# A change to a kernel

A Trainium2 kernel in Tile. Each change is traced through the code before it is run; then its result is given, and at the end why.

## The inputs

From the reference program:

~~~python
D_MODEL = 1024
BATCH = 1
SEQ = 256
DEPTH = 2
GLA_HEADS = 4
GLA_VW = D_MODEL // 2
GLA_DV = GLA_VW // GLA_HEADS
GLA_KW = GLA_VW // 2
GLA_DK = GLA_KW // GLA_HEADS
GLA_LORA = 16
GLA_TAU = 16.0
GLA_CHUNK = 64
RWKV_W = D_MODEL - GLA_VW
RWKV_HEAD = 64
RWKV_HEADS = RWKV_W // RWKV_HEAD
RWKV_W_LORA = 32
RWKV_A_LORA = 32
RWKV_G_LORA = 96
RWKV_LNX_EPS = 64e-5
ATT_HEADS = 8
ATT_HEAD = D_MODEL // ATT_HEADS
IDX_HEADS = 8
IDX_DIM = 64
TOPK_MAX = 256
Q_BLOCK = 128
ROPE_THETA = 10000.0
NEG = -1e30
PEER_HEADS = 8
PEER_DKEY = 128
PEER_NKEYS = 128
PEER_N_EXPERTS = PEER_NKEYS * PEER_NKEYS
PEER_TOPK = 16
PEER_TOKEN_BLOCK = 128
DN_ALPHA = (2 * DEPTH) ** 0.25
DN_BETA = (8 * DEPTH) ** -0.25
LN_EPS = 1e-5
N_EVEN = (DEPTH + 1) // 2
N_ODD = DEPTH // 2
GLA_SPLITS = (GLA_KW, GLA_KW, GLA_VW, GLA_VW, GLA_LORA)
RWKV_SPLITS = (RWKV_W, RWKV_W, RWKV_W, RWKV_W_LORA, RWKV_A_LORA, RWKV_G_LORA)
GLA_IN = sum(GLA_SPLITS)
RWKV_IN = sum(RWKV_SPLITS)
F32 = jnp.float32
def setup_inputs(seed: int = 0) -> dict:
    key = jax.random.key(seed)
    ks = iter(jax.random.split(key, 32))
    def nrm(shape, scale):
        return jax.random.normal(next(ks), shape, F32) * scale
    E, O, L, D = N_EVEN, N_ODD, DEPTH, D_MODEL
    return {
        'x': nrm((BATCH, SEQ, D), 1.0),
        'even_w_in': nrm((E, D, EVEN_IN), D ** -0.5),
        'gla_a_w2': nrm((E, GLA_LORA, GLA_KW), GLA_LORA ** -0.5),
        'gla_a_b': nrm((E, GLA_KW), 0.1),
        'gla_norm_g': 1.0 + nrm((E, GLA_DV), 0.05),
        'rwkv_mu': jax.random.uniform(next(ks), (E, RWKV_IN), F32, 0.0, 1.0),
        'rwkv_w0': jax.random.uniform(next(ks), (E, RWKV_W), F32, -6.5, -1.5),
        'rwkv_w2': nrm((E, RWKV_W_LORA, RWKV_W), 0.1 * RWKV_W_LORA ** -0.5),
        'rwkv_a0': nrm((E, RWKV_W), 0.1),
        'rwkv_a2': nrm((E, RWKV_A_LORA, RWKV_W), 0.5 * RWKV_A_LORA ** -0.5),
        'rwkv_g2': nrm((E, RWKV_G_LORA, RWKV_W), 2.0 * RWKV_G_LORA ** -0.5),
        'rwkv_k_k': 0.85 + nrm((E, RWKV_W), 0.05),
        'rwkv_k_a': 1.0 + nrm((E, RWKV_W), 0.05),
        'rwkv_r_k': nrm((E, RWKV_HEADS, RWKV_HEAD), 0.1),
        'rwkv_lnx_g': 1.0 + nrm((E, RWKV_W), 0.05),
        'rwkv_lnx_b': nrm((E, RWKV_W), 0.02),
        'even_w_out': nrm((E, D, D), DN_BETA * D ** -0.5),
        'odd_w_in': nrm((O, D, ODD_IN), D ** -0.5),
        'odd_w_out': nrm((O, D, D), DN_BETA * D ** -0.5),
        'mix_ln_g': 1.0 + nrm((L, D), 0.05),
        'mix_ln_b': nrm((L, D), 0.02),
        'peer_w_q': nrm((L, D, PEER_HEADS * PEER_DKEY), D ** -0.5),
        'peer_sub_keys': nrm((L, PEER_HEADS, 2, PEER_NKEYS, PEER_DKEY // 2), (PEER_DKEY // 2) ** -0.5),
        'peer_u': nrm((L, PEER_N_EXPERTS, D), D ** -0.5),
        'peer_v': nrm((L, PEER_N_EXPERTS, D), DN_BETA * PEER_HEADS ** -0.5),
        'ffn_ln_g': 1.0 + nrm((L, D), 0.05),
        'ffn_ln_b': nrm((L, D), 0.02),
    }
def setup_inputs(seed=0):
    import zlib
    import numpy as np
    out = dict(_drawn_inputs(seed))
    spreads = {}
    factors = {'gla_a_b': 4.795,
     'gla_norm_g': 4.148,
     'rwkv_w2': 8.0,
     'rwkv_a0': 3.375,
     'rwkv_k_k': 3.316,
     'rwkv_k_a': 2.895,
     'rwkv_lnx_g': 3.068,
     'rwkv_lnx_b': 5.055}
    for name, (base, spread) in spreads.items():
        noise = np.random.default_rng([zlib.crc32(name.encode()), seed]).standard_normal(out[name].shape)
        drawn = base * np.exp(spread * noise) if base else spread * noise
        out[name] = __import__('jax').numpy.asarray(drawn.astype(out[name].dtype))
    for name, factor in factors.items():
        out[name] = (out[name] * factor).astype(out[name].dtype)
    return out
~~~

## The kernel

This version passes the check below. Parts that the changes do not touch are left out, as marked.

~~~python
import math
from contextlib import ExitStack
import numpy as np
import concourse.bass as bass
import concourse.tile as tile
from concourse import mybir
from concourse._compat import with_exitstack
F32 = mybir.dt.float32
F32R = mybir.dt.float32r
U32 = mybir.dt.uint32
I32 = mybir.dt.int32
BF16 = mybir.dt.bfloat16
F16 = mybir.dt.float16
AF = mybir.ActivationFunctionType
OP = mybir.AluOpType
AX = mybir.AxisListType
PSUM = bass.MemoryType.PSUM
P = 128
T = 256
D = 1024
NE = 16384
HP = 8
SQ2 = math.sqrt(2.0)
KAPPA = math.exp(-0.5)
NEG = -1e30
MARK = -3e38
LN_EPS = 1e-5
LNX_EPS = 64e-5
CAND = ((0, 2, 16), (2, 2, 8), (4, 4, 4), (8, 8, 1))
NC = sum(na * nb for _, na, nb in CAND)
RATE = 1.65
GATE = 2.0 ** 15
TAIL = 8
HELD = 6
AHEAD = 84
CUT = 72
START = 50
PC = {}
def _cols():
    n = 0
    for name, w in (("w0", 4), ("a0", 4), ("kk", 4), ("ka", 4), ("rk", 4), ("lg", 4), ("lb", 4), ("mu", 14),
                    ("ab", 2), ("gn", 1)):
        PC[name] = n
        n += w
    return n
NPC = _cols()
MC = 1344 + T + 3 * P
DC = 4 * P + 6 * T
def ap(t, offset, dims):
    return bass.AP(tensor=t.tensor, offset=t.offset + offset, ap=dims)
class Core:
    def __init__(self, ctx, tc, a, stop):
        self.tc, self.nc, self.a, self.stop = tc, tc.nc, a, stop
        self.last = False
        pool = lambda name, bufs, **k: ctx.enter_context(tc.tile_pool(name=name, bufs=bufs, **k))
        self.const = pool("const", 1)
        self.raw = pool("raw", 3)
        self.hl = pool("hl", 3)
        self.xp = pool("xp", 1)
        self.small = pool("small", 2)
        self.acc_ps = pool("acc", 4, space=PSUM)
        self.w_ps = pool("wps", 4, space=PSUM)
        self.dram = pool("dram", 1, space=bass.MemoryType.DRAM)
    def load_raw(self, src):
        t = self.raw.tile([P, 1024], F32, name="raw")
        self.nc.sync.dma_start(t, src)
        return t
    def col_tile(self, w, i):
        return ap(w, i * P * 1024, [[1024, P], [1, 1024]])
    def row_tile(self, w, i):
        return ap(w, i * P * D, [[D, P], [1, D]])
    def split(self, src, h=None, l=None):
        raw = self.load_raw(src)
        if h is None:
            h = self.hl.tile([P, 1024], F32R, name="wh")
            l = self.hl.tile([P, 1024], F32R, name="wl")
        self.nc.scalar.copy(h, raw)
        self.nc.vector.tensor_sub(l, raw, h.bitcast(F32))
        return h, l
    def tiles(self, src, w, n):
        for i in range(n):
            yield self.split(src(w, i))
    def proj(self, out, h, l, xh, xl):
        mm = self.nc.tensor.matmul
        for k in range(8):
            s = slice(k * P, (k + 1) * P)
            mm(out, h[:, s], xh[:, k], start=k == 0, stop=False)
            mm(out, h[:, s], xl[:, k], start=False, stop=False)
            mm(out, l[:, s], xh[:, k], start=False, stop=k == 7)
    def accum(self, acc, ch, cl, vh, vl, first, last, tbs=(0, 1), dhs=(0, 1)):
        mm = self.nc.tensor.matmul
        for tb in tbs:
            c = slice(tb * P, (tb + 1) * P)
            for n, (x, y) in enumerate(((ch, vh), (ch, vl), (cl, vh))):
                for dh in dhs:
                    mm(acc[tb * 2 + dh], x[:, c], y[:, dh * 512:(dh + 1) * 512],
                       start=first and n == 0, stop=last and n == 2)
    def wps(self):
        return self.w_ps.tile([P, 512], F32, name="wps")
    def aps(self):
        return self.acc_ps.tile([P, 512], F32, name="acc")
    def accs(self):
        return [self.aps() for _ in range(4)]
    def consts(self):
        nc, a = self.nc, self.a
        c = self.const.tile([P, 3 * P + 16], F32, name="cst")
        nc.sync.dma_start(c, a["cst"])
        self.ident = c[:, 0:P]
        self.iota = self.const.tile([P, P, 4], F16, name="iota")
        nc.gpsimd.tensor_copy(self.iota, c[:, P:2 * P].unsqueeze(2).to_broadcast([P, P, 4]))
        self.ones = c[:, 2 * P:3 * P]
        self.iota16 = self.const.tile([P, 16, 16], BF16, name="iota16")
        nc.gpsimd.tensor_copy(self.iota16, c[:, 3 * P:3 * P + 16].unsqueeze(2).to_broadcast([P, 16, 16]))
        e = self.const.tile([P, 2], F32, name="eps")
        nc.vector.memset(e[:, 0:1], LN_EPS)
        nc.vector.memset(e[:, 1:2], LNX_EPS)
        self.eps = e
    def load_x(self):
        self.x = self.xp.tile([P, 2, D], F32, name="x")
        for tb in range(2):
            self.nc.sync.dma_start(self.x[:, tb], ap(self.a["x"], tb * P * D, [[D, P], [1, D]]))
            self.transpose_x(tb)
    def transpose_x(self, tb):
        nc = self.nc
        if tb == 0:
            self.xh = self.xp.tile([P, 8, T], F32R, name="xh")
            self.xl = self.xp.tile([P, 8, T], F32R, name="xl")
        for g in range(2):
            p = self.wps()
            for k in range(4):
                nc.tensor.transpose(p[:, k * P:(k + 1) * P],
                                    self.x[:, tb, (g * 4 + k) * P:(g * 4 + k + 1) * P], self.ident)
            o = (slice(None), slice(g * 4, g * 4 + 4), slice(tb * P, (tb + 1) * P))
            pv = p.rearrange("p (k t) -> p k t", k=4)
            nc.scalar.copy(self.xh[o], pv)
            nc.vector.tensor_sub(self.xl[o], pv, self.xh[o].bitcast(F32))
    def load_ln(self, row, dst):
        self.nc.sync.dma_start(dst, ap(self.a["ln"], row * 2 * D, [[0, P], [1, 2 * D]]))
        self.gb = dst
    def finish(self, acc, tb):
        V, S = self.nc.vector, self.nc.scalar
        x = self.x[:, tb]
        st = self.small.tile([P, 12], F32, name="st")
        ag = self.small.tile([P, 4], F32, name="ag")
        for dh in range(2):
            s = slice(dh * 512, (dh + 1) * 512)
            V.scalar_tensor_tensor(x[:, s], x[:, s], SQ2, acc[tb * 2 + dh], op0=OP.mult, op1=OP.add)
            V.bn_stats(st[:, dh * 6:dh * 6 + 6], x[:, s])
        V.bn_aggr(ag[:, 0:2], st)
        S.activation(ag[:, 2:3], ag[:, 1:2], AF.Sqrt, bias=self.eps[:, 0:1], scale=1.0)
        for dh in range(2):
            s = slice(dh * 512, (dh + 1) * 512)
            V.scalar_tensor_tensor(x[:, s], x[:, s], ag[:, 0:1], self.gb[:, s], op0=OP.subtract, op1=OP.mult)
            if dh == 0:
                V.reciprocal(ag[:, 3:4], ag[:, 2:3])
            V.scalar_tensor_tensor(x[:, s], x[:, s], ag[:, 3:4], self.gb[:, D:][:, s], op0=OP.mult, op1=OP.add)
            if self.last:
                self.nc.sync.dma_start(ap(self.out, tb * P * D + dh * 512, [[D, P], [1, 512]]), x[:, s])
        if not self.last:
            self.transpose_x(tb)
    def tail(self, acc, work, fresh):
        n = len(work)
        for tb in range(2):
            for dhs in ((0,), (1,)) if tb else ((0, 1),):
                for k, t in enumerate(work):
                    self.accum(acc, *t, fresh and k == 0, k == n - 1, (tb,), dhs)
            self.finish(acc, tb)
    def out_proj(self, layer, ct, held):
        acc = self.accs()
        w = self.a["wout"][layer]
        n = 8 - len(held)
        for k, (h, l) in enumerate(self.tiles(self.row_tile, w, n)):
            self.accum(acc, *ct[k], h, l, k == 0, False)
        self.tail(acc, [(*ct[k], *self.split(self.row_tile(w, k), *held[k - n])) for k in range(n, 8)], n == 0)
    def peer(self, layer):
        nc, a = self.nc, self.a
        V = nc.vector
        with ExitStack() as ctx:
            cp = ctx.enter_context(self.tc.tile_pool(name="cbuf", bufs=1))
            pk = ctx.enter_context(self.tc.tile_pool(name="pk", bufs=1))
            Ca, Cb = (cp.tile([P, n, T], F32, name=name) for name, n in (("Ca", CUT), ("Cb", P - CUT)))
            C = lambda i: Ca[:, i:i + 2] if i < CUT else Cb[:, i - CUT:i - CUT + 2]
            flat = [c.rearrange("p i t -> p (i t)") for c in (Ca, Cb)]
            space = [[0, START * T, CUT * T], [1, 0, (P - CUT) * T]]
            def scratch(n, dt=F32):
                w = n // 2 if dt == BF16 else n
                r = next(r for r in space if r[2] - r[1] >= w)
                s = flat[r[0]][:, r[1]:r[1] + w]
                r[1] += w
                return s if dt == F32 else s.bitcast(dt)
            skw = self.load_raw(ap(a["subk"], layer * P * 1024, [[1024, P], [1, 1024]]))
            sk = scratch(2048).rearrange("p (h c n) -> p h c n", h=8, c=2)
            nc.gpsimd.memset(sk, 0.0)
            for c in range(2):
                r = slice(c * 64, c * 64 + 64)
                nc.gpsimd.tensor_copy(sk[r, :, c], skw[r].rearrange("p (h n) -> p h n", h=8))
            qT = scratch(8 * T).rearrange("p (h t) -> p h t", h=8)
            wq = ap(a["wq"], layer * D * D, [[1, D * D]])
            for j, (h, l) in enumerate(self.tiles(self.col_tile, wq, 8)):
# ... lines 200 to 202 left out
                if j % 2:
                    nc.scalar.copy(qT[:, j - 1:j + 1].rearrange("p h t -> p (h t)"), p)
            picks = pk.tile([P, 4, T], F16, name="picks")
            state = {"k": 0, "m": 0}
            def background():
                for tb in range(2):
                    yield from self.route(tb, qT, sk, scratch, picks)
                for t4 in range(0, T, 4):
                    self.gates(pk, Ca, Cb, picks, t4, state["k"])
                    state["m"] = t4 + 4
                    yield 2.1
            work = background()
            budget = 0.0
            u = ap(a["u"], layer * NE * D, [[1, NE * D]])
            for i, (h, l) in enumerate(self.tiles(self.col_tile, u, P)):
# ... lines 218 to 220 left out
                if i % 2:
                    m = state["m"]
                    pv = p.rearrange("p (i t) -> p i t", i=2)
                    c = C(i - 1)
                    if m < T:
                        nc.scalar.activation(c[:, :, m:], pv[:, :, m:], AF.Gelu)
                    if m:
                        tmp = pk.tile([P, 2, T], F32, name="ge")
                        nc.scalar.activation(tmp[:, :, :m], pv[:, :, :m], AF.Gelu)
                        V.tensor_mul(c[:, :, :m], c[:, :, :m], tmp[:, :, :m])
                    state["k"] = i + 1
                budget += RATE
                while budget > 0 and work is not None:
                    n = next(work, None)
                    if n is None:
                        work = None
                    else:
                        budget -= n
            for _ in work or ():
                pass
            acc = self.accs()
            v = ap(a["v"], layer * NE * D, [[1, NE * D]])
            held, tail = [], []
            spare = None
            for i in range(P):
                if i >= P - TAIL:
                    h, l = held[i - P + TAIL]
                else:
                    h, l = self.split(self.row_tile(v, i))
                if i == AHEAD:
                    self.load_ln(2 * layer + 1, flat[1][:, 0:2 * D])
                    spare = cp.tile([P, CUT * T], F32R, name="spare", tag="Ca")
# ... lines 253 to 256 left out
                if i % 2 == 0:
                    if i < P - 4:
                        ch = pk.tile([P, 2, T], F32R, name="ch", tag="ohA", bufs=2)
                        cl = pk.tile([P, 2, T], F32R, name="cl", tag="ohB", bufs=2)
                    else:
                        ch, cl = (spare[:, o + n * 2 * T:o + (n + 1) * 2 * T].rearrange("p (i t) -> p i t", i=2)
                                  for n in range(2))
                        o += 4 * T
                    nc.scalar.copy(ch, C(i))
                    V.tensor_sub(cl, C(i), ch.bitcast(F32))
                if i < P - TAIL:
# ... lines 268 to 271 left out
    def gates(self, pk, Ca, Cb, picks, t4, k):
        nc = self.nc
        V = nc.vector
        p = self.aps()
        B = pk.tile([P, P, 4], F16, name="ohB", bufs=2)
        A = pk.tile([P, 2, P, 4], F16, name="ohA", bufs=2)
        bc = lambda n: picks[:, n, t4:t4 + 4].unsqueeze(1).to_broadcast([P, P, 4])
        V.tensor_tensor(B, self.iota, bc(1), op=OP.is_equal)
# ... lines 280 to 293 left out
    def route(self, tb, qT, sk, scratch, picks):
        nc = self.nc
        V = nc.vector
        ts = slice(tb * P, (tb + 1) * P)
# ... lines 298 to 341 left out
        V.tensor_scalar(q, pos, 8, None, op0=OP.bitwise_and)
        V.tensor_add(q, q, pos)
        V.tensor_scalar(m, pos, 32, None, op0=OP.is_ge)
        V.copy_predicated(fl, m, q)
        q, m = u(), u()
        V.tensor_scalar(q, pos, 12, None, op0=OP.bitwise_and)
        V.tensor_scalar(q, q, 3, 16, op0=OP.mult, op1=OP.add)
        V.tensor_add(q, q, pos)
        V.tensor_scalar(m, pos, 48, None, op0=OP.is_ge)
        V.copy_predicated(fl, m, q)
        q, m = u(), u()
        V.tensor_scalar(q, pos, 16, 896, op0=OP.mult, op1=OP.subtract)
        V.tensor_scalar(m, pos, 64, None, op0=OP.is_ge)
# ... lines 355 to 391 left out
    def even(self):
        nc, a = self.nc, self.a
        V, S, mm = nc.vector, nc.scalar, nc.tensor.matmul
# ... lines 395 to 397 left out
        with ExitStack() as ctx:
            mp = ctx.enter_context(self.tc.tile_pool(name="ev", bufs=1))
            tile = lambda name, *shape, **k: mp.tile([P, *shape], F32, name=name, **k)
# ... lines 401 to 415 left out
            self.bits = mp.tile([P, 3, P], I32, name="bits")
# ... lines 417 to 427 left out
            def project():
                h, l = first.pop(0) if first else next(stream)
                p = self.aps()
                self.proj(p[:, :T], h, l, self.xh, self.xl)
                return p
            def shifted(n, dst):
                for j in range(4 if n else 2):
                    i = j + (0, 2, 6, 10)[n]
                    p = project()
                    S.activation(dst[:, j], p[:, :T], AF.Copy, scale=omu[:, i:i + 1])
                    V.scalar_tensor_tensor(dst[:, j, 1:], p[:, :T - 1], col("mu", i), dst[:, j, 1:], op0=OP.mult,
                                           op1=OP.add)
# ... lines 440 to 494 left out
            def pairs(dst, src, w, bits):
                for c in range(2):
                    for n4 in range(0, 8, 4):
                        p = self.wps()
                        for n in range(4):
                            j, hh = divmod(n4 + n, 2)
                            mm(p[:, n * P:(n + 1) * P], src[:, 2 * j + c, hh], ar[:, 2 * j + c, w], start=True, stop=True)
                        V.tensor_tensor(dst[c][:, n4:n4 + 4].bitcast(U32), p.rearrange("p (n t) -> p n t", n=4).bitcast(U32),
                                        self.bits[:, bits].bitcast(U32).unsqueeze(1).to_broadcast([P, 4, P]),
                                        op=OP.bitwise_and)
# ... lines 505 to 549 left out
            rh, rl = (mp.tile([P, 4, T], F32R, name=n, tag=t) for n, t in (("rh", "v"), ("rl", "cs")))
            self.wkv(mp, (Lb, Rb, Lk, Rk), Tn, Tt, ar, vT, kT, bT, dsc, g, bon, rh, rl)
            gq, gk, gg = tile("gq", 2, T), tile("gk", 2, T), tile("gg", 4, T)
            GL = tile("GL", 1792, tag="lw")
# ... lines 554 to 565 left out
            def gate():
                for j in range(4):
                    S.copy(gg[:, j], project()[:, :T])
            ct = self.gla(mp, gq, gk, gvT, GL[:, 1024:].rearrange("p (j n e) -> p j n e", j=2, n=3), gate, gg, z, col)
            self.load_ln(0, tile("gb", 2 * D, tag="bh"))
            held = [tuple(mp.tile([P, D], F32R, name="held", tag=n) for n in t) for t in (
                ("ep", "gg"), ("Tn0", "Tn1"), ("Lk0", "Lk1"), ("k2", "lw"))]
            self.out_proj(0, [(rh[:, j], rl[:, j]) for j in range(4)] + ct, held)
    def inv_norm(self, r, sq, sums, sel, eps, scale=1.0):
        nc = self.nc
        V, S, mm = nc.vector, nc.scalar, nc.tensor.matmul
        N = sq.shape[-1]
# ... lines 578 to 583 left out
        else:
            S.activation(r, p[:, :N], AF.Sqrt, bias=eps, scale=scale)
        V.reciprocal(r, r)
        out = []
        per = 512 // N
        for j in range(4):
            if j % per == 0:
                out.append(self.wps())
            mm(out[-1][:, (j % per) * N:(j % per + 1) * N], sel[:, j], r, start=True, stop=True)
        return out
    def wkv(self, pp, L, Tn, Tt, ar, vT, kT, bT, dsc, g, bon, rh, rl):
        nc = self.nc
        V, S, mm = nc.vector, nc.scalar, nc.tensor.matmul
        f = lambda t: t.rearrange("p n t -> p (n t)")
        bc = lambda m, n: m.unsqueeze(1).to_broadcast([P, n, P])
        x4 = lambda name, *shape: pp.tile([P, *shape], F32, name=name, tag="x4", bufs=4)
        LbT, RbT, LkT, RkT = L
        groups = [(c, n4) for c in range(2) for n4 in (0, 4)]
        def product(l, r, c, n4):
            p = self.wps()
            for n in range(4):
                mm(p[:, n * P:(n + 1) * P], l(c, n4, n), r(c, n4, n), start=True, stop=True)
            return p
        lb, tn, tt = (lambda c, n4, n, t=t: t[c][:, n4 + n] for t in (LbT, Tn, Tt))
# ... lines 608 to 613 left out
        for c, n4 in groups:
            s4 = slice(n4, n4 + 4)
            p, q = product(tt, xx, c, n4), product(xx, tt, c, n4)
            V.tensor_add(f(Tn[c][:, s4]), f(Tn[c][:, s4]), p)
            V.tensor_add(f(Tt[c][:, s4]), f(Tt[c][:, s4]), q)
        for c, n4 in groups:
            p = product(lb, tn, c, n4)
            xs[c, n4] = x4("x", 4, P)
            S.copy(f(xs[c, n4]), p)
        for c, n4 in groups:
            s4 = slice(n4, n4 + 4)
            p, q = product(xx, tt, c, n4), self.wps()
            pv, qv = (t.rearrange("p (n t) -> p n t", n=n) for t, n in ((p, 4), (q, 8)))
            for n in range(4):
                mm(qv[0:64, n], Tt[c][:, n4 + n, 0:64], xs[c, n4][:, n, 0:64], start=True, stop=True)
            for b in range(0, P, 64):
                S.copy(Tt[c][b:b + 32, s4, b + 32:b + 64], pv[b:b + 32, :, b + 32:b + 64])
            V.tensor_copy(Tn[c][32:64, s4, 0:32], qv[32:64, 0:4, 0:32])
        for c in range(2):
            p = self.wps()
            pv = p.rearrange("p (n t) -> p n t", n=8)
            for n in range(8):
                mm(pv[64:, n], LbT[c][:, n, 64:], Tn[c][:, n, 0:64], start=True, stop=True)
            x = x4("x", 8, 64)
            nc.gpsimd.memset(x[0:64], 0.0)
            S.copy(x[64:], pv[64:])
            p = self.wps()
            pv = p.rearrange("p (n t) -> p n t", n=8)
            for n in range(8):
                mm(pv[0:64, n], x[:, n], Tt[c][:, n, 64:], start=True, stop=True)
            V.tensor_copy(Tt[c][0:64, :, 64:], pv[0:64])
        self.dump("Tt", Tt[0])
        S0 = pp.tile([P, 4, P], F32, name="S0", tag="ths")
        nc.gpsimd.memset(S0, 0.0)
        heads = [(j, hh, 2 * j + hh, slice(hh * 64, hh * 64 + 64), slice(j * P + hh * 64, j * P + hh * 64 + 64))
                 for j in range(4) for hh in range(2)]
        def columns(dst, left, right, more=()):
            for n4 in range(0, 8, 4):
                p = self.wps()
                for n in range(4):
                    j = (n4 + n) // 2
                    o = p[:, n * P:(n + 1) * P]
                    mm(o, left[:, n4 + n], right[:, j * P:(j + 1) * P], start=True, stop=not more)
                    for l, r in more:
                        mm(o, l(j), r(j), start=False, stop=True)
                for hh in range(2):
                    op = V.tensor_copy if hh else S.copy
                    op(dst.rearrange("p (j h i) -> p j h i", j=4, h=2)[:, n4 // 2:n4 // 2 + 2, hh],
                       p.rearrange("p (j h i) -> p j h i", j=2, h=2)[:, :, hh, hh * 64:hh * 64 + 64])
        for c in range(2):
            tc_ = slice(c * P, (c + 1) * P)
            rhs, sa = x4("rhs", 512), x4("sa", 512)
            columns(rhs, LkT[c], vT[:, c],
                    [(lambda j: ar[:, 2 * j + c, 0], lambda j: S0[:, j])] if c else ())
            columns(sa, Tt[c], rhs)
            if c == 0:
                p = self.wps()
                for j in range(4):
                    e = slice(j * P, (j + 1) * P)
                    mm(p[:, e], kT[:, e], vT[:, c, e], start=True, stop=False)
                    mm(p[:, e], bT[:, e], sa[:, e], start=False, stop=True)
                for hh in range(2):
                    h = slice(hh * 64, hh * 64 + 64)
                    V.tensor_mul(S0[h, :, h], p.rearrange("p (j i) -> p j i", j=4)[h, :, h],
                                 dsc[h].unsqueeze(2).to_broadcast([64, 4, 64]))
            p = self.wps()
            o = [p[:, j * P:(j + 1) * P] for j in range(4)]
            for j, hh, n, h, e in heads:
                mm(o[j][h], vT[:, c, e], RkT[c][:, n], start=j == 0, stop=False, skip_group_check=True)
            if c:
                for j in range(4):
                    mm(o[j], S0[:, j], ar[:, 2 * j + c, 1], start=False, stop=False, skip_group_check=True)
            for j, hh, n, h, e in heads:
                mm(o[j][h], sa[:, e], RbT[c][:, n], start=False, stop=j == 3, skip_group_check=True)
            yc = x4("yc", 4, P)
            S.copy(yc, p.rearrange("p (j t) -> p j t", j=4))
            sq = x4("sq", 4, P)
            S.activation(sq, yc, AF.Square)
            rs = self.inv_norm(pp.tile([P, P], F32, name="rn"), sq, self.bsum, self.bsel, self.eps[:, 1:2], 1.0 / 64)[0]
            V.tensor_mul(yc, yc, rs.rearrange("p (j t) -> p j t", j=4))
            V.tensor_mul(yc, yc, g[:, :, tc_])
            V.tensor_add(yc, yc, bon[:, :, tc_])
            S.copy(rh[:, :, tc_], yc)
            V.tensor_sub(rl[:, :, tc_], yc, rh[:, :, tc_].bitcast(F32))
            self.dump("y%d" % c, yc)
    def gla(self, mp, gq, gk, gvT, St, gate, gg, z, col):
        nc = self.nc
        V, S, mm = nc.vector, nc.scalar, nc.tensor.matmul
        fl = lambda t: t.rearrange("p j t -> p (j t)")
        G = mp.tile([P, 2048], F32, name="G", tag="kh")
        e, ki = (G[:, o:o + 2 * T].rearrange("p (j t) -> p j t", j=2) for o in (1024, 1536))
        V.scalar_tensor_tensor(fl(e), fl(z), -1.0, fl(z), op0=OP.mult, op1=OP.max)
        S.activation(fl(e), fl(e), AF.Exp, scale=-1.0)
        S.activation(fl(e), fl(e), AF.Ln, bias=self.ones[:, 0:1], scale=1.0)
        V.scalar_tensor_tensor(fl(z), fl(z), 0.0, fl(e), op0=OP.min, op1=OP.subtract)
        b = mp.tile([P, 2, 4, 64], F32, name="b", tag="wagl")
        bf = b.rearrange("p j n t -> p (j n t)")
        for j in range(2):
            V.tensor_tensor_scan(b[:, j].rearrange("p n t -> p (n t)"), self.reset[:, 0:T], z[:, j], 0.0,
                                 op0=OP.mult, op1=OP.add)
        qi = mp.tile([P, 2, 2, T], F32, name="qi", tag="ep")
        nc.gpsimd.memset(qi, 0.0)
        dec = mp.tile([P, 2, 4], F32, name="dec")
        v4 = lambda t: t.rearrange("p j (n t) -> p j n t", n=4)
        S.activation(fl(e), bf, AF.Exp, scale=1.0 / 16)
        for hh in range(2):
            h = slice(hh * 64, hh * 64 + 64)
            V.scalar_tensor_tensor(qi[h, :, hh], gq[h], 0.125, e[h], op0=OP.mult, op1=OP.mult)
        S.activation(fl(ki), bf, AF.Exp, scale=-1.0 / 16)
        V.tensor_mul(fl(ki), fl(ki), fl(gk))
        ko = e
        bl = b[:, :, :, 63]
        S.activation(dec, bl, AF.Exp, scale=1.0 / 16)
        for j in range(2):
            V.tensor_sub(v4(ko)[:, j], bl[:, j].unsqueeze(2).to_broadcast([P, 4, 64]), b[:, j])
        S.activation(fl(ko), fl(ko), AF.Exp, scale=1.0 / 16)
        V.tensor_mul(fl(ko), fl(ko), fl(gk))
        koT = mp.tile([P, 4, T], F32, name="koT", tag="k2")
        nc.gpsimd.memset(koT, 0.0)
        p = self.aps()
        for c in range(2):
            for j in range(2):
                nc.tensor.transpose(p[:, c * T + j * P:c * T + (j + 1) * P], ko[:, j, c * P:(c + 1) * P], self.ident)
        for hh in range(2):
            h = slice(hh * 64, hh * 64 + 64)
            S.copy(koT[h, hh::2], p.rearrange("p (c d) -> p c d", c=2)[h])
        AT = G[:, 0:1024].rearrange("p (n t) -> p n t", n=8)
        for c in range(2):
            p = self.aps()
            for j in range(2):
                mm(p[:, j * T:(j + 1) * T], ki[:, j, c * P:(c + 1) * P], qi[:, j, :, c * P:(c + 1) * P],
                   start=True, stop=True)
            V.tensor_tensor(AT[:, c * 4:c * 4 + 4].bitcast(U32), p.rearrange("p (n t) -> p n t", n=4).bitcast(U32),
                            self.bits[:, 2].bitcast(U32).unsqueeze(1).to_broadcast([P, 4, P]), op=OP.bitwise_and)
        for n in range(3):
            for j in range(2):
                p = self.aps()
                for hh in range(2):
                    h, hd = slice(hh * 64, hh * 64 + 64), 2 * j + hh
                    mm(p[h, :P], koT[:, n, hd * 64:(hd + 1) * 64], gvT[:, n // 2, hd * P:(hd + 1) * P],
                       start=True, stop=True)
                if n == 0:
                    S.copy(St[:, j, 0], p[:, :P])
                else:
                    V.scalar_tensor_tensor(St[:, j, n], St[:, j, n - 1], dec[:, j, n:n + 1], p[:, :P], op0=OP.mult,
                                           op1=OP.add)
        o = [ki, e]
        sq = G[:, 0:1024].rearrange("p (n t) -> p n t", n=4)
        for hd in range(4):
            j, hh = divmod(hd, 2)
            p = self.aps()
            for c in range(2):
                mm(p[:, c * P:(c + 1) * P], gvT[:, c, hd * P:(hd + 1) * P], AT[:, c * 4 + hd], start=c == 0,
                   stop=False, skip_group_check=True)
            for n in range(1, 4):
                mm(p[:, n * 64:(n + 1) * 64], St[:, j, n - 1], qi[:, j, hh, n * 64:(n + 1) * 64], start=False,
                   stop=n == 3, skip_group_check=True)
            S.copy(o[j][:, hh], p[:, :T])
        gate()
        cth = self.xp.tile([P, 8, T], F32R, name="xh")
        ctl = self.xp.tile([P, 8, T], F32R, name="xl")
        for j in range(2):
            S.activation(fl(sq[:, 2 * j:2 * j + 2]), fl(o[j]), AF.Square)
        rs = self.inv_norm(z[:, 0], sq, self.osum, self.osel, self.eps[:, 0:1], 1.0 / P)
        S.activation(fl(sq), fl(gg), AF.Tanh, scale=0.5)
        V.tensor_scalar(fl(sq), fl(sq), 0.5, 0.5, op0=OP.mult, op1=OP.add)
        V.tensor_mul(fl(sq), fl(sq), fl(gg))
        for j in range(2):
            js = slice(2 * j, 2 * j + 2)
            V.scalar_tensor_tensor(fl(o[j]), fl(o[j]), col("gn", 0), fl(sq[:, js]), op0=OP.mult, op1=OP.mult)
            V.tensor_mul(fl(o[j]), fl(o[j]), rs[j])
            S.copy(cth[:, js], o[j])
            V.tensor_sub(ctl[:, js], o[j], cth[:, js].bitcast(F32))
        return [(cth[:, j], ctl[:, j]) for j in range(4)]
    def dsa(self):
        nc, a = self.nc, self.a
        V, S, mm = nc.vector, nc.scalar, nc.tensor.matmul
        scale = 128 ** -0.5
        with ExitStack() as ctx:
            mp = ctx.enter_context(self.tc.tile_pool(name="ds", bufs=1))
            tmp = ctx.enter_context(self.tc.tile_pool(name="dst", bufs=2))
            dc = mp.tile([P, DC], F32, name="dcst")
            nc.sync.dma_start(dc, a["dcst"])
            perm = [dc[:, n * P:(n + 1) * P] for n in range(4)]
            o = 4 * P
            rope = [(dc[:, o + 2 * n * T:o + (2 * n + 1) * T], dc[:, o + (2 * n + 1) * T:o + (2 * n + 2) * T])
                    for n in range(2)]
            causf = [dc[:, o + (4 + n) * T:o + (5 + n) * T] for n in range(2)]
            causal = [t.bitcast(U32) for t in causf]
            wi = mp.tile([P, 2, 8], F32, name="wi")
            ki = mp.tile([P, T], F32, name="ki")
            kz = mp.tile([P, 2, T], F32, name="kz")
            nc.gpsimd.memset(kz, 0.0)
            qi = mp.tile([P, 4, T], F32, name="qi")
            k = mp.tile([P, T], F32, name="k")
            q = mp.tile([P, 8, T], F32, name="q")
            vn = mp.tile([P, 2, P], F32, name="vn")
            madd = mp.tile([P, 2, T], F32, name="madd")
            dest = [(ki, 1, 2)] + [(qi[:, j], 1, 1) for j in range(4)] + [(k, 0, 0), None] + \
                [(q[:, j], 0, 0) for j in range(8)]
            work = self.indexer(tmp, mp, qi, kz, wi, causal, causf, madd)
            for j, (h, l) in enumerate(self.tiles(self.col_tile, a["win1"], 15)):
                p = self.aps()
                self.proj(p[:, :T], h, l, self.xh, self.xl)
                x = tmp.tile([P, T], F32, name="x")
                S.copy(x, p[:, :T])
                if dest[j] is None:
                    p = self.wps()
                    for b in range(2):
                        nc.tensor.transpose(p[:, b * P:(b + 1) * P], x[:, b * P:(b + 1) * P], self.ident)
                    S.copy(vn.rearrange("p b d -> p (b d)"), p[:, :T])
                    continue
                d, w, n = dest[j]
                c, sn = rope[w]
                p = self.wps()
                mm(p[:, :T], perm[n], x, start=True, stop=True)
                y = tmp.tile([P, T], F32, name="y")
                V.tensor_mul(y, p[:, :T], sn)
                if j == 0:
                    p = self.wps()
                    mm(p[:, :T], perm[3], x, start=True, stop=True)
                    V.tensor_mul(d, p[:, :T], c)
                    for hh in range(2):
                        r = slice(hh * 64, hh * 64 + 64)
                        V.tensor_add(kz[r, hh], d[r], y[r])
                    p = self.wps()
                    for b in range(2):
                        nc.tensor.transpose(p[:, b * P:(b + 1) * P], x[:, b * P:(b + 1) * P], self.ident)
                    S.activation(wi, p[:, :T].rearrange("p (b c) -> p b c", b=2)[:, :, 64:72], AF.Copy,
                                 scale=8 ** -0.5 * 64 ** -0.5)
                else:
                    nc.gpsimd.tensor_mul(x, x, c)
                    V.tensor_add(d, x, y)
                if j >= 6:
                    for _ in range(6):
                        next(work, None)
            for _ in work:
                pass
            cth = mp.tile([P, 8, T], F32R, name="cth")
            ctl = mp.tile([P, 8, T], F32R, name="ctl")
            self.load_ln(2, mp.tile([P, 2 * D], F32, name="gb"))
            held = [mp.tile([P, 2 * D], F32R, name="held", tag="dcst" if n == HELD else f"held{n}") for n in range(HELD + 1)]
            held = [(t[:, 0:D], t[:, D:]) for t in held] + [(None, None)] * (7 - HELD)
            for tb in range(2):
                W = (tb + 1) * P
                ts = slice(tb * P, (tb + 1) * P)
                pr = mp.tile([P, 8, T], F32, name="pr", bufs=2)
                st = mp.tile([P, 3, 8], F32, name="st", bufs=2)
                for h in range(0, 8, 2):
                    p = self.wps()
                    pv = p.rearrange("p (h s) -> p h s", h=2)[:, :, :W]
                    for i in range(2):
                        mm(pv[:, i], q[:, h + i, ts], k[:, :W], start=True, stop=True)
                    V.scalar_tensor_tensor(pr[:, h:h + 2, :W], pv, scale,
                                           madd[:, tb, :W].unsqueeze(1).to_broadcast([P, 2, W]), op0=OP.mult, op1=OP.add)
                V.tensor_reduce(st[:, 0], pr[:, :, :W], axis=AX.X, op=OP.max, negate=True)
                for h in range(8):
                    S.activation(pr[:, h, :W], pr[:, h, :W], AF.Exp, bias=st[:, 0, h:h + 1], scale=1.0,
                                 accum_out=st[:, 1, h:h + 1])
                V.reciprocal(st[:, 2], st[:, 1])
                pT = mp.tile([P, 2, 8, P], F32, name="pT", bufs=2)
                for h in range(8):
                    V.tensor_scalar(pr[:, h, :W], pr[:, h, :W], st[:, 2, h:h + 1], None, op0=OP.mult)
                for sb in range(tb + 1):
                    for h4 in range(0, 8, 4):
                        p = self.wps()
                        for h in range(4):
                            nc.tensor.transpose(p[:, h * P:(h + 1) * P], pr[:, h4 + h, sb * P:(sb + 1) * P], self.ident)
                        S.copy(pT[:, sb, h4:h4 + 4].rearrange("p h t -> p (h t)"), p)
                for h4 in range(0, 8, 4):
                    p = self.wps()
                    for sb in range(tb + 1):
                        mm(p, vn[:, sb], pT[:, sb, h4:h4 + 4].rearrange("p h t -> p (h t)"), start=sb == 0, stop=sb == tb)
                    pv = p.rearrange("p (h t) -> p h t", h=4)
                    S.copy(cth[:, h4:h4 + 4, ts], pv)
                    V.tensor_sub(ctl[:, h4:h4 + 4, ts], pv, cth[:, h4:h4 + 4, ts].bitcast(F32))
            self.out_proj(1, [(cth[:, j], ctl[:, j]) for j in range(8)], held)
    def indexer(self, tmp, mp, qi, kz, wi, causal, causf, madd):
        nc = self.nc
        V, S, mm = nc.vector, nc.scalar, nc.tensor.matmul
        for tb in range(2):
            W = (tb + 1) * P
            ts = slice(tb * P, (tb + 1) * P)
            sc = mp.tile([P, T], F32, name="sc", bufs=2)
            for j in range(4):
                p = self.wps()
                pv = p.rearrange("p (h t) -> p h t", h=2)
                mm(pv[:, :, :W], qi[:, j, ts], kz[:, :, :W], start=True, stop=True)
                for hh in range(2):
                    rl = tmp.tile([P, T], F32, name="rl")
                    S.activation(rl[:, :W], pv[:, hh, :W], AF.Relu)
                    w = wi[:, tb, 2 * j + hh:2 * j + hh + 1]
                    if j + hh == 0:
                        V.tensor_scalar(sc[:, :W], rl[:, :W], w, None, op0=OP.mult)
                    else:
                        V.scalar_tensor_tensor(sc[:, :W], rl[:, :W], w, sc[:, :W], op0=OP.mult, op1=OP.add)
                    yield
            wk = mp.tile([P, T], F32, name="wk", bufs=2)
            m8 = mp.tile([P, 8], F32, name="m8", bufs=2)
            V.memset(wk[:, :W], NEG)
            V.copy_predicated(wk[:, :W], causal[tb][:, :W], sc[:, :W])
            for r in range(8):
                V.max(m8, wk[:, :W])
                V.match_replace(wk[:, :W], m8, wk[:, :W], MARK)
                yield
            V.tensor_scalar(wk[:, :W], wk[:, :W], MARK, None, op0=OP.is_equal)
            V.tensor_mul(wk[:, :W], wk[:, :W], causf[tb][:, :W])
            V.tensor_scalar(madd[:, tb, :W], wk[:, :W], -NEG, NEG, op0=OP.mult, op1=OP.add)
    def zero_scratch(self, pool):
        W = P * (P + 1)
        self.scr = [self.dram.tile([16, W], F32, name=f"scr{n}") for n in range(2)]
        z = pool.tile([P, W // 64], F32, name="zeros", tag="gg")
        self.nc.gpsimd.memset(z, 0.0)
        self.nc.sync.dma_start(ap(self.scr[1], 0, [[W // 8, P], [W // 64, 8], [1, W // 64]]),
                               z.unsqueeze(1).to_broadcast([P, 8, W // 64]))
    def blocks(self, pp, LbT, Tn, Tt):
        nc = self.nc
        V, S = nc.vector, nc.scalar
        B, W = 16, P * (P + 1)
        DU = pp.tile([P, 2, B * B], F32, name="DU", tag="ths")
        D, U = (DU[:, n].rearrange("p (m j) -> p m j", m=B) for n in range(2))
        R = pp.tile([P, B * B], F32, name="R", tag="x4", bufs=4)
# ... lines 936 to 942 left out
        for i in range(1, B):
            w = R[:, :i * i].rearrange("p (m j) -> p m j", m=i)
            V.tensor_mul(w, U[:, :i, :i], D[:, :i, i].unsqueeze(1).to_broadcast([P, i, i]))
            V.tensor_reduce(U[:, :i, i], w, axis=AX.X, op=OP.add)
        nc.sync.dma_start(diag(self.scr[1]), U)
        for c in range(2):
            nc.sync.dma_start(Tt[c], full(self.scr[1], c))
            for n4 in range(0, 8, 4):
                p = self.wps()
                for n in range(4):
                    nc.tensor.transpose(p[:, n * P:(n + 1) * P], Tt[c][:, n4 + n], self.ident)
                S.copy(Tn[c][:, n4:n4 + 4].rearrange("p n t -> p (n t)"), p)
    def dump(self, name, t):
        if self.stop and name in self.stop:
            self.nc.sync.dma_start(self.stop[name], t)
def layout(x, even_w_in, gla_a_w2, gla_a_b, gla_norm_g, rwkv_mu, rwkv_w0, rwkv_w2, rwkv_a0, rwkv_a2, rwkv_g2,
           rwkv_k_k, rwkv_k_a, rwkv_r_k, rwkv_lnx_g, rwkv_lnx_b, even_w_out, odd_w_in, odd_w_out, peer_w_q, peer_sub_keys, peer_u, peer_v, mix_ln_g, mix_ln_b, ffn_ln_g, ffn_ln_b):
    f = lambda t: np.ascontiguousarray(t)
    def cols(m):
        t = m.reshape(m.shape[:-2] + (8, P, m.shape[-1] // P, P))
        return f(np.moveaxis(t, (-2, -3, -4, -1), (-4, -3, -2, -1))).reshape(m.shape[:-2] + (-1, 1024))
# ... lines 964 to 970 left out
    gq, gk, gv, gg, gal, r, k, v, wl, al, gl = np.split(
        w, np.cumsum([256, 256, 512, 512, 16, 512, 512, 512, 32, 32]), axis=1)
    z = lambda n: np.zeros((D, n), np.float32)
    win0 = np.concatenate([wl, al, z(64), gl, gal, z(16), k, r, v, gq, gk, gv, gg], 1)
# ... lines 975 to 997 left out
    for n, mask in enumerate((i < j, i <= j, (i <= j) & (i // 64 == j // 64))):
        mcst[:, 1344 + T + n * P:1344 + T + (n + 1) * P] = mask
    q, k, v, qi, ki, wi = np.split(odd_w_in[0], np.cumsum([1024, 128, 128, 512, 64]), axis=1)
    win1 = np.concatenate([ki, wi, z(56), qi, k, v, q], 1)
    dcst = np.zeros((P, DC), np.float32)
# ... lines 1003 to 1006 left out
    for n, dim in ((0, 128), (1, 64)):
# ... lines 1008 to 1012 left out
        dcst[:, o:o + T] = np.tile(c, (P // half, 1))
        dcst[:, o + T:o + 2 * T] = np.tile(np.concatenate([-sn, sn], 0), (P // dim, 1))
    for tb in range(2):
# ... lines 1016 to 1026 left out
def tile_kernel(ctx: ExitStack, tc: tile.TileContext, a, out: bass.AP):
    c = Core(ctx, tc, a, None)
    c.out = out
    c.consts()
    c.load_x()
    for layer in range(2):
        (c.dsa if layer else c.even)()
        c.last = layer == 1
        c.peer(layer)
def kernel(**inputs):
    import concourse.bacc as bacc
    from concourse.bass_utils import run_bass_kernel_spmd
    nc = bacc.Bacc("TRN2", target_bir_lowering=False, num_devices=1)
    arrays = layout(**{n: np.asarray(t) for n, t in inputs.items()})
    a = {n: nc.dram_tensor(n, t.shape, mybir.dt.from_np(t.dtype), kind="ExternalInput").ap()
         for n, t in arrays.items()}
    out = nc.dram_tensor("out", (T, D), F32, kind="ExternalOutput").ap()
    with tile.TileContext(nc) as tc:
        tile_kernel(tc, a, out)
    r = run_bass_kernel_spmd(nc, [arrays], core_ids=[0])
    return r.results[0]["out"].reshape(1, T, D)
~~~

## The check

Each version is built for the chip and then run in the instruction-level simulator with its race detector on. The run must end, and the outputs must be finite and agree with the reference within bounds. A version can fail by a data race, a semaphore race, a deadlock, NaN or inf, wrong values, a read of memory that it has not written, or a refusal by the build. The simulator fills memory that was never written with NaN and refuses most reads of bytes that still belong to an earlier tile. Tile gives a tile its slot at its first write; tiles of one tag take their slots in the order in which the code first writes them, while other ready work may be reordered; a deadlock over slots is found when the kernel is built.

## Change 1, to the kernel above

~~~diff
--- before.py
+++ after.py
@@ -32,6 +32,8 @@
 GATE = 2.0 ** 15
 TAIL = 8
 HELD = 6
+STEPS = 4
+PAIRS = {12: (0,), 13: (2,), 14: (4, 6)}
 AHEAD = 84
 CUT = 72
 START = 50
@@ -812,6 +814,41 @@
             dest = [(ki, 1, 2)] + [(qi[:, j], 1, 1) for j in range(4)] + [(k, 0, 0), None] + \
                 [(q[:, j], 0, 0) for j in range(8)]
             work = self.indexer(tmp, mp, qi, kz, wi, causal, causf, madd)
+            cth = mp.tile([P, 8, T], F32R, name="cth")
+            ctl = mp.tile([P, 8, T], F32R, name="ctl")
+            def attend(h):
+                for tb in range(2):
+                    W = (tb + 1) * P
+                    ts = slice(tb * P, W)
+                    pr = mp.tile([P, 2, W], F32, name=f"pr{tb}", bufs=2)
+                    st = mp.tile([P, 3, 2], F32, name=f"st{tb}", bufs=2)
+                    p = self.wps()
+                    pv = p.rearrange("p (h s) -> p h s", h=2)[:, :, :W]
+                    for i in range(2):
+                        mm(pv[:, i], q[:, h + i, ts], k[:, :W], start=True, stop=True)
+                    V.scalar_tensor_tensor(pr, pv, scale, madd[:, tb, :W].unsqueeze(1).to_broadcast([P, 2, W]),
+                                           op0=OP.mult, op1=OP.add)
+                    self.late = V.tensor_reduce(st[:, 0], pr, axis=AX.X, op=OP.max, negate=True)
+                    for i in range(2):
+                        S.activation(pr[:, i], pr[:, i], AF.Exp, bias=st[:, 0, i:i + 1], scale=1.0,
+                                     accum_out=st[:, 1, i:i + 1])
+                    V.reciprocal(st[:, 2], st[:, 1])
+                    for i in range(2):
+                        S.activation(pr[:, i], pr[:, i], AF.Copy, scale=st[:, 2, i:i + 1])
+                    p = self.wps()
+                    pv = p.rearrange("p (s h t) -> p s h t", s=2, h=2)[:, :tb + 1]
+                    for sb in range(tb + 1):
+                        for i in range(2):
+                            nc.tensor.transpose(pv[:, sb, i], pr[:, i, sb * P:(sb + 1) * P], self.ident)
+                    pT = mp.tile([P, tb + 1, 2, P], F32, name=f"pT{tb}", bufs=2)
+                    S.copy(pT, pv)
+                    p = self.wps()
+                    pv = p[:, :T]
+                    for sb in range(tb + 1):
+                        mm(pv, vn[:, sb], pT[:, sb].rearrange("p h t -> p (h t)"), start=sb == 0, stop=sb == tb)
+                    pv = pv.rearrange("p (h t) -> p h t", h=2)
+                    S.copy(cth[:, h:h + 2, ts], pv)
+                    V.tensor_sub(ctl[:, h:h + 2, ts], pv, cth[:, h:h + 2, ts].bitcast(F32))
             for j, (h, l) in enumerate(self.tiles(self.col_tile, a["win1"], 15)):
                 p = self.aps()
                 self.proj(p[:, :T], h, l, self.xh, self.xl)
@@ -844,49 +881,14 @@
                 else:
                     nc.gpsimd.tensor_mul(x, x, c)
                     V.tensor_add(d, x, y)
-                if j >= 6:
-                    for _ in range(6):
+                if j >= 4:
+                    for _ in range(STEPS):
                         next(work, None)
-            for _ in work:
-                pass
-            cth = mp.tile([P, 8, T], F32R, name="cth")
-            ctl = mp.tile([P, 8, T], F32R, name="ctl")
+                for h in PAIRS.get(j, ()):
+                    attend(h)
             self.load_ln(2, mp.tile([P, 2 * D], F32, name="gb"))
             held = [mp.tile([P, 2 * D], F32R, name="held", tag="dcst" if n == HELD else f"held{n}") for n in range(HELD + 1)]
             held = [(t[:, 0:D], t[:, D:]) for t in held] + [(None, None)] * (7 - HELD)
-            for tb in range(2):
-                W = (tb + 1) * P
-                ts = slice(tb * P, (tb + 1) * P)
-                pr = mp.tile([P, 8, T], F32, name="pr", bufs=2)
-                st = mp.tile([P, 3, 8], F32, name="st", bufs=2)
-                for h in range(0, 8, 2):
-                    p = self.wps()
-                    pv = p.rearrange("p (h s) -> p h s", h=2)[:, :, :W]
-                    for i in range(2):
-                        mm(pv[:, i], q[:, h + i, ts], k[:, :W], start=True, stop=True)
-                    V.scalar_tensor_tensor(pr[:, h:h + 2, :W], pv, scale,
-                                           madd[:, tb, :W].unsqueeze(1).to_broadcast([P, 2, W]), op0=OP.mult, op1=OP.add)
-                V.tensor_reduce(st[:, 0], pr[:, :, :W], axis=AX.X, op=OP.max, negate=True)
-                for h in range(8):
-                    S.activation(pr[:, h, :W], pr[:, h, :W], AF.Exp, bias=st[:, 0, h:h + 1], scale=1.0,
-                                 accum_out=st[:, 1, h:h + 1])
-                V.reciprocal(st[:, 2], st[:, 1])
-                pT = mp.tile([P, 2, 8, P], F32, name="pT", bufs=2)
-                for h in range(8):
-                    V.tensor_scalar(pr[:, h, :W], pr[:, h, :W], st[:, 2, h:h + 1], None, op0=OP.mult)
-                for sb in range(tb + 1):
-                    for h4 in range(0, 8, 4):
-                        p = self.wps()
-                        for h in range(4):
-                            nc.tensor.transpose(p[:, h * P:(h + 1) * P], pr[:, h4 + h, sb * P:(sb + 1) * P], self.ident)
-                        S.copy(pT[:, sb, h4:h4 + 4].rearrange("p h t -> p (h t)"), p)
-                for h4 in range(0, 8, 4):
-                    p = self.wps()
-                    for sb in range(tb + 1):
-                        mm(p, vn[:, sb], pT[:, sb, h4:h4 + 4].rearrange("p h t -> p (h t)"), start=sb == 0, stop=sb == tb)
-                    pv = p.rearrange("p (h t) -> p h t", h=4)
-                    S.copy(cth[:, h4:h4 + 4, ts], pv)
-                    V.tensor_sub(ctl[:, h4:h4 + 4, ts], pv, cth[:, h4:h4 + 4, ts].bitcast(F32))
             self.out_proj(1, [(cth[:, j], ctl[:, j]) for j in range(8)], held)
     def indexer(self, tmp, mp, qi, kz, wi, causal, causf, madd):
         nc = self.nc
~~~

### Trace

1. Hunks in order. Hunk 1 adds `STEPS = 4` and `PAIRS = {12: (0,), 13: (2,), 14: (4, 6)}`. Hunk 2 moves the `cth`/`ctl` tile() calls above the projection loop and adds `attend(h)`, with tags `pr0`, `pr1`, `st0`, `st1`, `pT0`, `pT1` (bufs=2 each), three `wps` tiles per `tb`, and reads of `q`, `k`, `vn`, `madd`. Hunk 3 changes `if j >= 6` with six `next` calls into `if j >= 4` with `STEPS` calls, removes the drain `for _ in work: pass`, and calls `attend` from `PAIRS`. It also deletes the old attention loop with tags `pr`, `st`, `pT`.

2. Does `attend(h)` read `q` rows that exist? `dest` is: 0 for `ki`, 1 to 4 for `qi`, 5 for `k`, 6 for None, 7 to 14 for `q[:, 0]` to `q[:, 7]`. At j=12 the rows `q[:, 0..5]` are written, and `attend(0)` reads 0 and 1. At j=13 rows 0..6 are written, and `attend(2)` reads 2 and 3. At j=14, `V.tensor_add(d, x, y)` writes `q[:, 7]` before `attend(4)` and `attend(6)`, which read 4 to 7. `k` comes from j=5 and `vn` from j=6. All of them precede the reads in program order.

3. Does the indexer start too early at j=4? The first `next` runs its matmul on `qi[:, 0, ts]` and `kz`, and reads `wi`. Trip j=0 wrote `kz` and `wi`, and `qi[:, 0..3]` are complete once j=4 has run its `tensor_add`. The four calls at j=4 reach indexer pairs 0 and 1, and those at j=5 reach pairs 2 and 3. The early start is covered.

4. How many `next` calls complete the indexer? Each `tb` yields once per `(j, hh)`, 4 × 2 = 8, and once per `r in range(8)`, 8 more, so 16. Two values of `tb` give 32 yields. The statement `V.tensor_scalar(madd[:, tb, :W], ...)` comes after the sixteenth yield of its `tb`. Hence `madd[:, 0, :128]` is written during call 17, and `madd[:, 1, :256]` during call 33, the one that exhausts the generator.

5. How many calls have run at each trip? Trip j=6 takes `continue` before the `if j >= 4` block, so it makes none. Running totals: j=4: 4, j=5: 8, j=7: 12, j=8: 16, j=9: 20, j=10: 24, j=11: 28, j=12: 32, j=13: 36 requested, with call 33 ending the generator. So `madd[:, 0]` is written at j=9, and `madd[:, 1]` at j=13.

6. Which reads of `madd` come before call 33? At j=12, after exactly 32 calls, `PAIRS.get(12)` gives `(0,)` and `attend(0)` is traced. For `tb=0` it reads `madd[:, 0, :128]`, written at j=9. For `tb=1`, W = 256, and `V.scalar_tensor_tensor(pr, pv, scale, madd[:, tb, :W]...)` reads `madd[:, 1, 0:256]`. The only write of those columns is in call 33, traced at j=13. No memset or other statement touches `madd`.

7. Could Tile move the later write ahead of the read? Dependencies are taken from the order in which the code touches the tile, so the read at j=12 before the write at j=13 becomes a write-after-read edge. The write waits for the read, which preserves the wrong order. The tile has its slot from the `madd[:, 0]` write, so the read lands in allocated bytes whose second half this tile never wrote. Those bytes are either NaN fill or left from pools of layer 0 such as `cbuf`, `pk` or `ev`, which are closed when `ds` opens. This read is certain on every schedule.

8. Did the older text have this guard? `for _ in work: pass` stood before the attention loop and forced call 33 before any `madd` read. With the drain gone, completion rests on the count, and the count is one call short at j=12. For j=13 and j=14 the generator is exhausted first, so `attend(2)`, `attend(4)` and `attend(6)` read complete data.

9. Remaining places: PSUM. In `attend`, the score tile holds `pv[:, i]` at columns i·256, two closed groups with `start=True, stop=True` and disjoint columns. The transposes fill (tb+1)·256 columns of a 512-column bank. The last tile accumulates `sb` = 0..tb into 256 columns with `start=sb == 0`. Each tile is evacuated before the fourth-next `wps` needs its slot, and no tile is held across more than its own consumers, so four buffers suffice without a cycle.

10. Operands. `pr` is [P, 2, W] and `pv` is [P, 2, W]; the Vector instruction has one PSUM tensor, and `madd` is in SBUF, which respects the Trainium skill's PSUM page on at most one PSUM tensor input. `tensor_reduce` writes `st[:, 0]`, [P, 2]. `S.activation(pr[:, i], ..., AF.Copy, scale=st[:, 2, i:i + 1])` uses a [P, 1] scale, as the ScalarE page of the Trainium skill allows. `pT` at `tb=1` is [P, 2, 2, P], matching `pv` of four 128-column blocks. `pT[:, sb]` flattened is 256 columns, matching `p[:, :T]`.

11. Space and slots. Old `pr` and `pT` took 8192 bytes each, twice, so 32768. The new tags take 2·(1024 + 2048) for `pr` and the same for `pT`, 12288 in all, and the `st` tags are tiny; the pool shrinks. `held` with tag `dcst` needs `dc` finished. Its last readers are the rope multiplications at j=14 and the `causf` reads in call 33, all traced before `held` is first written in `out_proj`. `self.late` is only stored in the printed lines.

12. Weighing. Everything else closes. The single fault is the read of `madd[:, 1, 0:256]` at j=12 by `attend(0)`, one generator step before its write. It is deterministic and independent of scheduling. The simulator should meet it first as a read of unwritten or foreign bytes; a NaN reaching `pr` would only be the consequence of the same read if it were let through.

Verdict before the run: it reads memory that it has not written, or goes out of bounds (chance of passing: 3 in 100).

### Result

The version read memory that it had not written, or went out of bounds.

~~~text
RuntimeError: Attempt to read data for sbuf tensor madd_10533 (id: 1300) accessed memory that's potentially conflicting with
  - spare_9604 (line 254, id: 1132)
~~~

## Trying a fix

Step 6 found this fault: `attend(0)` at j=12 reads `madd[:, 1, 0:256]` after 32 of 33 generator calls. The message's `madd_10533` is that tile; `spare_9604` is layer 0's tile whose bytes the unwritten columns still carry. Raising `STEPS` completes the generator earlier without moving `PAIRS`.

~~~diff
--- before.py
+++ after.py
@@ -33,5 +33,5 @@
 TAIL = 8
 HELD = 6
-STEPS = 4
+STEPS = 5
 PAIRS = {12: (0,), 13: (2,), 14: (4, 6)}
 AHEAD = 84
~~~

With five calls a trip from j=4 and none at j=6, the totals are 5, 10, 15, 20, 25, 30 and 35 at j=11, so call 33 writes `madd[:, 1]` before `attend(0)`. The fifth call at j=4 reads `qi[:, 2]`, written at j=3. No tile is added. What remains is a second fault in `attend` that the first one hid, such as a slot deadlock; its shapes and bank use give no sign of one. Chance of passing: 91 in 100.

The patched version passed the check.

The patched version passed, and the forecast held; it was not run on a chip. `STEPS = 5` cures the fault: call 33 is traced at j=11, ahead of every read of `madd`. `PAIRS` and `attend` stay as the change set them, and beyond that only the trace order differs, in that some indexer calls are traced in earlier trips. A drain of `work` before `attend(0)` would be another place to mend.

## Why change 1 failed

A consumer of a tile must stand after the call that writes it, and a statement after the last yield runs only in the call that ends the generator. Before the change, attention stood after the whole projection loop, whose six calls at each of j=7 to 14 reach call 33 at j=12; `for _ in work: pass` found nothing left to run.

A chip would be harmed (not run): by the code's order, old data would be added to the scores of heads 0 and 1 for the second 128 tokens, and the write at j=13 comes too late.

The trace in hindsight. The trace's prediction was right, and steps 4 to 6 decided it. Step 8 is false in a detail: it says that the drain forced call 33, but the old loop had made 36 calls by the end of j=12, and the guard was the place of attention after the loop. Step 7 left open whether the bytes were "either NaN fill or left from pools of layer 0"; the result settles it as a `cbuf` tile. The conclusions on PSUM slots and space in steps 9 and 11 are consistent with the patched version, which leaves `attend` as it is.

To carry over. When a change places consumers of what a generator writes among the `next` calls, count the calls made before each consumer, skipped trips included. A statement after the last yield needs one call more than the number of yields.
